# A change to a kernel

A Trainium2 kernel in raw Bass. Each change is traced through the code before it is run; then its result is given, and at the end why.

## The inputs

From the reference program:

~~~python
D_MODEL = 1024
BATCH = 1
SEQ = 256
DEPTH = 1
GRID_W = 64
CTX_LEN = 256
RMS_EPS = 1e-6
N_MOD = 6
NA_HEADS = 8
NA_HEAD_DIM = 64
NA_WIDTH = NA_HEADS * NA_HEAD_DIM
WIN_ROWS = 8
WIN_COLS = 16
NA_QCB = 16
NA_KCB = 32
HG_HEADS = 4
HG_DK = 128
HG_DV = 128
HG_KEY_WIDTH = HG_HEADS * HG_DK
HG_WIDTH = HG_HEADS * HG_DV
HG_CHUNK = 64
GQA_Q_HEADS = 8
GQA_KV_HEADS = 2
GQA_HEAD_DIM = 64
GQA_Q_WIDTH = GQA_Q_HEADS * GQA_HEAD_DIM
GQA_KV_WIDTH = GQA_KV_HEADS * GQA_HEAD_DIM
GQA_BLOCK = 128
ROPE_THETA = 10000.0
N_BRANCHES = 3
BRANCH_W = 512
N_GROUPS = 4
EXPERTS_PER_GROUP = 4
N_EXPERTS = N_GROUPS * EXPERTS_PER_GROUP
TOP_K = 2
EXPERT_HIDDEN = 512
IN_SPLITS = (NA_WIDTH, NA_WIDTH, NA_WIDTH,
             HG_KEY_WIDTH, HG_KEY_WIDTH, HG_KEY_WIDTH, HG_WIDTH, HG_WIDTH,
             GQA_Q_WIDTH, GQA_KV_WIDTH, GQA_KV_WIDTH,
             D_MODEL, D_MODEL, D_MODEL)
kernel_name = 'hybrid_na_hgrn2_gqa_hmoe_dit'
_drawn_inputs = setup_inputs
def setup_inputs(seed: int = 0) -> dict:
    key = jax.random.key(seed)
    ks = iter(jax.random.split(key, 32))
    d = D_MODEL
    def nrm(shape, s):
        return jax.random.normal(next(ks), shape, jnp.float32) * s
    return {
        'x': nrm((BATCH, SEQ, d), 1.0),
        'c': nrm((BATCH, d), 1.0),
        'ctx': nrm((BATCH, CTX_LEN, d), 1.0),
        'c_ctx': nrm((d,), 1.0),
        'w_ada': nrm((DEPTH, d, N_MOD * d), 0.5 * d ** -0.5),
        'b_ada': nrm((DEPTH, N_MOD * d), 0.02),
        'g_mix': 1.0 + nrm((DEPTH, d), 0.1),
        'g_ffn': 1.0 + nrm((DEPTH, d), 0.1),
        'w_in': nrm((DEPTH, d, IN_COLS), d ** -0.5),
        'na_rpb': nrm((DEPTH, NA_HEADS, 2 * WIN_ROWS - 1, 2 * WIN_COLS - 1), 0.1),
        'hg_lb_logits': nrm((DEPTH, 2, HG_KEY_WIDTH), 1.0),
        'hg_norm_g': 1.0 + nrm((DEPTH, HG_DV), 0.1),
        'gqa_qnorm_g': 1.0 + nrm((DEPTH, GQA_HEAD_DIM), 0.1),
        'gqa_knorm_g': 1.0 + nrm((DEPTH, GQA_HEAD_DIM), 0.1),
        'w_branch': nrm((DEPTH, N_BRANCHES, BRANCH_W, d), BRANCH_W ** -0.5),
        'w_out': nrm((DEPTH, d, d), d ** -0.5),
        'w_group_router': nrm((DEPTH, d, N_GROUPS), d ** -0.5),
        'b_group_router': nrm((DEPTH, N_GROUPS), 0.01),
        'w_expert_router': nrm((DEPTH, d, N_EXPERTS), d ** -0.5),
        'b_expert_router': nrm((DEPTH, N_EXPERTS), 0.01),
        'w_exp_gate': nrm((DEPTH, N_EXPERTS, d, EXPERT_HIDDEN), d ** -0.5),
        'w_exp_up': nrm((DEPTH, N_EXPERTS, d, EXPERT_HIDDEN), d ** -0.5),
        'w_exp_down': nrm((DEPTH, N_EXPERTS, EXPERT_HIDDEN, d), EXPERT_HIDDEN ** -0.5),
        'g_final': 1.0 + nrm((d,), 0.1),
    }
def setup_inputs(seed=0):
    import zlib
    import numpy as np
    out = dict(_drawn_inputs(seed))
    spreads = {}
    factors = {'b_ada': 3.642,
     'g_mix': 2.972,
     'na_rpb': 8.0,
     'hg_norm_g': 4.031,
     'gqa_qnorm_g': 8.0,
     'gqa_knorm_g': 8.0,
     'b_group_router': 53.874,
     'b_expert_router': 64.0,
     'g_ffn': 4.481}
    for name, (base, spread) in spreads.items():
        noise = np.random.default_rng([zlib.crc32(name.encode()), seed]).standard_normal(out[name].shape)
        drawn = base * np.exp(spread * noise) if base else spread * noise
        out[name] = jnp.asarray(drawn.astype(out[name].dtype))
    for name, factor in factors.items():
        out[name] = (out[name] * factor).astype(out[name].dtype)
    return out
~~~

## The kernel

This version passes the check below. Parts that the changes do not touch are left out, as marked.

~~~python
import numpy as np
import concourse.bass as bass
from concourse import mybir
from concourse.alu_op_type import AluOpType as ALU
from contextlib import ExitStack
F32 = mybir.dt.float32
I32 = mybir.dt.int32
I8 = mybir.dt.int8
U32 = mybir.dt.uint32
ACT = mybir.ActivationFunctionType
AX = mybir.AxisListType
P = 128
D = 1024
KD = D // P
L = 256
# ... lines 16 to 21 left out
HGH = 4
# ... lines 23 to 37 left out
FRONT = ["ff", "fb", "hq", "hg", "nq", "hi", "nk", "nv", "gq", "gkv"]
# ... lines 39 to 43 left out
RING_SLOTS = (3, 4, 5, 6, 7, 0, 9, 8, 1, 2)
LAP = 2 * len(RING_SLOTS) + 3
# ... lines 46 to 49 left out
SLOT_OF = [n % FSLOTS for n in range(len(FRONT))]
USES = [len([n for n in range(1, len(FRONT)) if SLOT_OF[n] == s]) for s in range(FSLOTS)]
MIXES = 4
# ... lines 53 to 66 stand in the diff
    if name in ("ff", "fb"):
        n = 4
    elif name[:2] in ("br",):
# ... lines 70 to 73 left out
FILLS = [f for g in FRONT if g[:3] != "out" for f in group_fills(g)]
# ... lines 75 to 79 left out
POOLED = (6, 7, 8, 9, 4, 5, 10, 11)
LOOP_SUMS = 6
PARTS = 4
PART_K = KD // PARTS
PARTS_BEHIND = {name: range(4 * i, 4 * i + 4) for i, name in enumerate(("hq", "hg", "nq", "hi", "nk", "nv"))}
PARTS_BEHIND["gq"], PARTS_BEHIND["gate0"] = range(24, 26), range(26, 32)
def fill_no(name, i=0):
    return [f[:2] for f in FILLS].index((name, i))
def multiplied(name):
    return max(n for n, f in enumerate(FILLS) if f[0] == name) + 1
def emptied(n):
    who = FILLS[n][2]
# ... lines 92 to 103 stand in the diff
SHARED += [(f"lev{v}", i) for v in range(LEVELS) for i in range(NT)] + [("s0", i) for i in range(2)]
SHARED += [("lev8", i) for i in range(2)] + [("o", i) for i in range(2)] + [("osq", i) for i in range(2)]
def ada_in_step(i):
    return [POOLED[i]] if 0 <= i < LOOP_SUMS else []
for _i in range(STEPS):
    SHARED += [("ada", g) for g in ada_in_step(_i)]
    if _i == GQA_TURN:
        SHARED += [("gqT", 0), ("gqT", 1), ("gkT", 0)]
    SHARED += [("pT", 2 * _i), ("pT", 2 * _i + 1)]
def shared_no(name, i=0):
    return SHARED.index((name, i))
def build(nc, d):
    ctx = ExitStack()
    with ctx:
        TOTAL = 56470
        sb = ctx.enter_context(nc.sbuf_tensor("sb", [P, TOTAL], F32))
        banks = [ctx.enter_context(nc.psum_tensor(f"bank{i}", [P, 512], F32)) for i in range(8)]
        proj = banks[0:3]
        part_bank = {2: banks[5], 6: banks[2], 7: banks[6], 5: banks[7]}
# ... lines 123 to 126 left out
        def at(start, *dims):
            n = int(np.prod(dims))
            v = sb[:, start:start + n]
            if len(dims) == 2:
                v = v.rearrange("p (a b) -> p a b", b=dims[1])
            if len(dims) == 3:
                v = v.rearrange("p (a b c) -> p a b c", b=dims[1], c=dims[2])
            return v
# ... lines 135 to 147 left out
        gkv = at(A0 + 11264, 4, 256)
        B0 = A0 + 3 * SLOT
        hT = at(B0, KD, 2 * L)
        F0 = B0 + 4096
        T_lat = at(F0, 8, L)
        forget = at(F0, 2, 8, L)
        ada_mix.append(at(F0, KD, 512))
# ... lines 155 to 160 stand in the diff
        gates = at(F0 + 2048, 3 * KD, L)
        o_sb, o_tmp = at(F0, 4, L), at(F0 + 1024, 4, L)
        b_rows = at(F0, 2, 512)
        C0 = F0 + 8192
# ... lines 165 to 170 left out
        AT = at(C0 + 4096, 4, 512)
# ... lines 172 to 188 left out
        gq = at(C0 + 10240, NT, 512)
# ... lines 190 to 225 left out
        sums = keep(32)
# ... lines 227 to 240 left out
        passes_f = keep(1)
        slot_weight = keep(LAST)
# ... lines 243 to 248 stand in the diff
        ada_sum = {g: at(F0 + 4096 + 512 * i, 512) for i, g in enumerate(ROW_GROUPS)}
        ada_sum.update({10: at(C0, 512), 11: at(C0 + 512, 512)})
# ... lines 251 to 253 left out
        places = [[p[:, 512 * b:512 * b + 512] for b in range(4)]
                  for p in places + [spare.rearrange("p t d -> p (t d)"), tables_half]]
        places.append([q[:, 512 * b:512 * b + 512] for q in (at(C0 + 4096, SLOT // 4), quarter) for b in range(2)])
# ... lines 257 to 264 left out
        def sem(name):
            return ctx.enter_context(nc.semaphore(name))
# ... lines 267 to 274 left out
        place_in = [sem(f"place_in{i}") for i in range(LAP)]
        pass_in = [sem(f"pass_in{m}") for m in range(3)]
        ada_in, ada_part_used, ada_summed = [sem("ada_in0"), sem("ada_in1")], sem("ada_part_used"), sem("ada_summed")
        fill_ready = sem("fill_ready")
        out_by = {"act": sem("fill_out_act"), "dve": sem("fill_out_dve"), "sums": sem("fill_out_sums")}
        shared_ready, shared_out = sem("shared_ready"), sem("shared_out")
        rms_ready, rms_root, c_ready = sem("rms_ready"), sem("rms_root"), sem("c_ready")
        h_ready = sem("h_ready")
        sums_ready = sem("operand_sums_ready")
        part_ready, part_copied = sem("part_products_ready"), sem("part_products_copied")
# ... lines 285 to 326 left out
        def wait_emptied(eng, n):
            who, count_ = emptied(n)
            eng.wait_ge(out_by[who], count_)
        def w_part(name, fh, kh):
            w = slot[SLOT_OF[FRONT.index(name)]].rearrange("p (k f) -> p k f", f=512)
            return w[:, 4 * kh:4 * kh + 4, 256 * fh:256 * fh + 256]
# ... lines 333 to 345 stand in the diff
            first, n = u % LAP, 512 * len(b)
            if first < 2 * len(RING_SLOTS):
                start = 2048 * (first % 2) + 512 * b[0]
                return slot[RING_SLOTS[first // 2]][:, start:start + n]
            if first == LAP - 3:
                return spare.rearrange("p t d -> p (t d)")[:, 512 * b[0]:512 * b[0] + n]
            if first == LAP - 2:
# ... lines 353 to 363 left out
        def _(sp):
            def load_blocks(u, b):
                n, kind, h, e = u // 12, u // 4 % 3, u // 2 % 2, u % 2
                row = d["expert_w"][6 * n + 3 * e + kind, :, 2048 * h + 512 * b[0]:2048 * h + 512 * (b[-1] + 1)]
                sp.dma_start(blocks_of(u, b), row).then_inc(place_in[u % LAP], 16)
            def load_unit(u):
                if in_parts(u):
                    load_blocks(u, (0, 1))
                    load_blocks(u, (2, 3))
                else:
                    load_blocks(u, (0, 1, 2, 3))
# ... lines 375 to 385 left out
            for i in range(4):
                sp.dma_start(hT[:, 2 * i:2 * i + 2, :], d["xcT"][:, 2 * i:2 * i + 2, :]).then_inc(x_in[i], 16)
# ... lines 388 to 394 left out
            for n, name in enumerate(FRONT):
                if name == "ff":
                    continue
                if earlier(n):
                    sp.wait_ge(fill_ready, multiplied(FRONT[earlier(n)[-1]]))
                if name == "gate5":
                    sp.wait_ge(pv_out, 2)
                    load_both(0)
# ... lines 403 to 410 stand in the diff
                    sp.wait_ge(gqa_ready, 1)
                    load_unit(LAP - 2)
                    sp.wait_ge(shared_out, shared_no("pT", 2 * STEPS - 1) + 1)
                    sp.wait_ge(pv_out, 4)
                    load_both(2)
                cols = SLOT // 2 if name == "gkv" else SLOT
                s = SLOT_OF[n]
                sp.dma_start(slot[s][:, 0:cols], d["front_w"][n, :, 0:cols]).then_inc(w_in_[s], 16)
                if name == "hq":
                    sp.wait_ge(ones_set, 1)
                    for q in range(2 * NT):
# ... lines 422 to 428 stand in the diff
                        sp.wait_ge(ada_part_used, q - 1)
                    sp.dma_start(ada_part[q % 2], d["ada_w"][q, :, :]).then_inc(ada_in[q % 2], 16)
                if name == "gate2":
# ... lines 432 to 438 stand in the diff
            load_both(5)
            load_both(6)
            sp.wait_ge(out_by["dve"], 12)
# ... lines 442 to 453 left out
            for u in range(LAP + 2, LOADS):
                if (u - LAP) % 2 == 0:
                    wait_half_used((u - LAP) // 2)
# ... lines 457 to 475 left out
        def _(pool):
            steps = [0]
            def link(ins):
                steps[0] += 1
                ins.then_inc(p_step, 1)
                pool.wait_ge(p_step, steps[0])
            pool.wait_ge(small_in, 16)
            for c_, s_, g in ((qcos, qsin, "gqn"), (kcos, ksin, "gkn")):
# ... lines 484 to 486 left out
                last = pool.tensor_tensor(s_, sm("sin"), gs, ALU.mult)
            last.then_inc(g_tab, 1)
# ... lines 489 to 491 left out
            pool.tensor_tensor(x_sums[2], x_part(1, 0), x_sums[1], ALU.subtract)
            pool.tensor_tensor(x_sums[3], x_part(1, 1), x_part(0, 1), ALU.subtract).then_inc(sums_ready, 1)
            def weight_sums(name):
                s = w_sums[name]
                g = FRONT.index(name)
                pool.wait_ge(w_in_[SLOT_OF[g]], 16 * len([m for m in earlier(g) + [g] if m]))
                if name == "nk":
# ... lines 499 to 511 stand in the diff
            pool.wait_ge(c_ready, 1)
            for q in range(PARTS * len(POOLED)):
                if q == 13:
                    weight_sums("hi")
                if q == 16:
                    last_weight_sum("hi")
                if q == 18:
                    weight_sums("nk")
                if q == 21:
                    last_weight_sum("nk")
                if q == 24:
# ... lines 523 to 528 stand in the diff
                    pool.wait_ge(xy_ready, LEVELS + 2)
                if q == 4 * PARTS:
                    pool.wait_ge(shared_out, shared_no("kc", 3) + 1)
                w = ada_part[q % 2].rearrange("p (k c) -> p k c", k=PART_K)
                if 5 <= q < 20:
                    for k in range(PART_K):
                        last = pool.tensor_scalar(w[:, k, :], w[:, k, :], cvec[:, k0 + k, 0:1], None, ALU.mult)
                else:
                    last = pool.tensor_tensor(w, w, cvec[:, k0:k0 + PART_K, 0:1].broadcast_to([P, PART_K, 512]), ALU.mult)
                link(last)
# ... lines 539 to 542 left out
                    ins = pool.tensor_tensor(ada_sum[g], ada_sum[g], w[:, 0, :], ALU.add)
                ins.then_inc(ada_part_used, 1)
# ... lines 545 to 550 stand in the diff
            rk = g_ms[:, 16:24].rearrange("p (a b) -> p a b", b=2).unsqueeze(3).broadcast_to([P, 4, 2, HD])
            q16 = gq.rearrange("p t (h c) -> p (t h) c", c=HD)
            k4 = gkv[:, :, 0:128].rearrange("p t (h c) -> p t h c", c=HD)
            link(pool.tensor_tensor(q16, q16, rq, ALU.mult))
            link(pool.tensor_tensor(k4, k4, rk, ALU.mult))
            for x, rot, c_, s_, nh in ((gq, g_rot, qcos, qsin, NH), (gkv, k_rot, kcos, ksin, 2)):
# ... lines 557 to 565 left out
                    link(pool.tensor_tensor(xh, xh, c_[:, t, :].unsqueeze(1).broadcast_to([P, nh, HD]), ALU.mult))
                    link(pool.tensor_tensor(x[:, t, 0:nh * HD], x[:, t, 0:nh * HD], rot[:, t, :], ALU.add))
# ... lines 568 to 573 stand in the diff
                pool.wait_ge(y_out, 2 * n + 2)
                pool.indirect_dma_start(d["y_rows"][:, :], bass.IndirectOffsetOnAxis(token_rows[:, n:n + 1], 0), y_sb, None,
# ... lines 576 to 590 left out
        def _(act):
            act.dma_start(cvec, d["cvec"]).then_inc(c_in, 16)
            act.dma_start(small[:, 0:SMALL_FIRST], d["small_w"][:, 0:SMALL_FIRST]).then_inc(first_in, 16)
            for k in range(0, KD, 2):
                act.wait_ge(x_in[k // 2], 16)
                act.activation(sq[:, k, :], hT[:, k, :], ACT.Square).then_inc(sq_by["act"], 1)
# ... lines 597 to 603 left out
            for g in range(MIXES):
                act.wait_ge(mix_ready, g + 1)
                if g > 1:
                    act.wait_ge(shared_ready, shared_no("mix", g - 2) + 1)
                act.activation(ada_rows[:, g % 2, :], score[g % 2][:, :], ACT.Copy).then_inc(mix_out, 1)
            act.wait_ge(for_root, 1)
            act.activation(lb_e, lb_e, ACT.Exp).then_inc(rooted, 1)
            def fill(n):
# ... lines 612 to 615 left out
                two = ps[:, :].rearrange("p (a b) -> p a b", a=2)
                done = out_by["act"]
                if name in ("ff", "fb"):
                    act.activation(forget[:, :, 4 * (name == "fb") + i, :], two, ACT.Sigmoid).then_inc(done, 1)
                elif name in ("hq", "hg"):
                    raw, sig = (QR, sig_q) if name == "hq" else (bT, sig_g)
                    act.activation(raw[:, 2 * i:2 * i + 2, :], two, ACT.Copy)
                    act.activation(sig[:, 2 * i:2 * i + 2, :], two, ACT.Sigmoid).then_inc(done, 1)
                elif name == "nq":
                    act.activation(na_q[:, 2 * i:2 * i + 2, :], two, ACT.Copy, scale=QSCALE).then_inc(done, 1)
                elif name == "gq":
# ... lines 627 to 637 stand in the diff
                dst = k_level.rearrange("p h l -> p (h l)").rearrange("p (b s m) -> p b s m", s=2, m=m)
                act.activation(dst, two_halves(A0 + 7168, 3 * HALF, m, HALF), ACT.Copy).then_inc(k_level_ready, 1)
            def copy_first(name):
# ... lines 641 to 648 stand in the diff
            for v in range(LEVELS):
                if 0 < v < LEVELS - 1:
                    level_keys(v + 1)
                if v < 2:
                    fill(fill_no("nq", v))
                if v == 3:
                    copy_first("hi")
# ... lines 656 to 658 left out
            act.wait_ge(shared_out, shared_no("o", 1) + 1)
            act.activation(o_tmp, o_sb, ACT.Square).then_inc(o_sq, 1)
            for i in range(2):
                act.wait_ge(shared_ready, shared_no("osq", i) + 1)
                act.activation(o_tmp[:, 2 * i:2 * i + 2, :],
                               shared[shared_no("osq", i) % 2][:, :].rearrange("p (a b) -> p a b", a=2),
                               ACT.Sqrt, bias=sm("eps"), scale=1.0 / P).then_inc(shared_out, 1)
            for i in range(STEPS):
                for e in range(2):
                    act.wait_ge(max_ready, 2 * i + e + 1)
                    if i:
                        act.wait_ge(shared_ready, shared_no("pT", 2 * i - 2 + e) + 1)
                    act.activation(probs[:, e, :], score[e][:, :], ACT.Exp, bias=nmax[:, 2 * i + e:2 * i + e + 1],
# ... lines 672 to 681 stand in the diff
            act.activation(stat[:, 4:5], sm("eps"), ACT.Sqrt)
            for t in range(NT):
# ... lines 684 to 702 left out
            act.activation(x_nat[:, 1, :], x_nat[:, 1, :], ACT.Copy, scale=x1_inv[:, 1:2]).then_inc(xn_ready, 1)
# ... lines 704 to 707 left out
            def pair(n):
                act.wait_ge(gate_ready, n + 1)
                act.wait_ge(he_ready, n)
                act.activation(sl, banks[2][:, :], ACT.Silu).then_inc(silu_ready, 1)
                act.wait_ge(turned, n + 1)
                act.wait_ge(down_ready, 2 * n)
                act.activation(heT, banks[6][:, :].rearrange("p (a b) -> p a b", b=P), ACT.Copy).then_inc(heT_ready, 1)
# ... lines 715 to 749 left out
        def _(pe):
            def take_slot(n):
                pe.wait_ge(w_in_[SLOT_OF[n]], 16 * len([m for m in earlier(n) + [n] if m]))
            def lhs(w, k, c, width=512):
                return w[:, k * width + c:k * width + c + P]
            def fill(n, ks=range(KD)):
                name, i, _ = FILLS[n]
                ps = banks[BANK_OF[n]]
                before = [m for m in range(n) if BANK_OF[m] == BANK_OF[n]]
                if before and ks[0] == 0:
# ... lines 760 to 765 stand in the diff
                    take_slot(g)
# ... lines 767 to 773 stand in the diff
                                            start=(k == 0), stop=(k == KD - 1))
                elif name == "gq":
                    for k in range(KD):
                        ins = pe.matmul(ps[:, :], hT[:, k, i * P:(i + 1) * P], w[:, k * 512:(k + 1) * 512],
                                        start=(k == 0), stop=(k == KD - 1))
                elif name == "gkv":
# ... lines 780 to 784 left out
                elif name[:2] == "br":
                    b = int(name[2])
                    src = (aT, bT, cT)[b]
# ... lines 788 to 791 left out
                elif name[:3] == "out":
                    for k in ks:
                        if name == "out0" and i == 0 and k % 2 == 0:
                            pe.wait_ge(out_by["dve"], 8 + k // 2 + 1)
                        ins = pe.matmul(ps[:, :], yT[:, k, i * P:(i + 1) * P], w[:, k * 512:(k + 1) * 512],
                                        start=(k == 0), stop=(k == KD - 1))
                if ks[-1] < KD - 1:
                    return
# ... lines 800 to 809 stand in the diff
                take_slot(FRONT.index(name))
                if name == "hi":
                    wait_emptied(pe, fill_no("nq", 0))
                    pe.wait_ge(mix_out, MIXES)
                if name == "nk":
                    pe.wait_ge(out_by["sums"], sums_no("hi", 4))
                if name == "nv":
                    wait_emptied(pe, fill_no("nk"))
                part_product(name, 1, w_part(name, 0, 0), x_part(0, 0))
            def fourth(name):
                pe.wait_ge(sums_ready, 1)
                if name == "hi":
                    wait_emptied(pe, fill_no("nq", 1))
                if name == "nk":
                    wait_emptied(pe, fill_no("hi"))
# ... lines 825 to 827 left out
            def sixth(name):
                pe.wait_ge(sums_ready, operand_no(name, 2))
                part_product(name, 6, w_sums[name][1], x_sums[1])
            def seventh(name):
                pe.wait_ge(sums_ready, operand_no(name, 3))
                part_product(name, 7, w_part(name, 1, 0), x_sums[3])
            def fifth(name):
                part_product(name, 5, w_sums[name][0], x_sums[0])
            def third(name):
# ... lines 837 to 842 stand in the diff
                return shared[n % 2]
            def level(v):
                pe.wait_ge(xy_ready, v + 1)
                pe.wait_ge(k_level_ready, v)
                for t in range(NT):
                    ps = take_shared(shared_no(f"lev{v}", t))
# ... lines 849 to 874 left out
            def ctx_state():
                pe.wait_ge(shared_out, shared_no("kc", 3) + 1)
                wait_emptied(pe, fill_no("hi"))
# ... lines 878 to 887 left out
            def outputs():
                pe.wait_ge(xy_ready, LEVELS + 2)
                pe.wait_ge(shared_out, shared_no("lev8", 1) + 1)
# ... lines 891 to 909 left out
            def turn_gqa_queries():
                pe.wait_ge(gqa_ready, 1)
                for i in range(2):
                    ps = take_shared(shared_no("gqT", i))
                    for r in range(2):
                        for t in range(NT):
                            src = gq[:, t, (2 * i + r) * P:(2 * i + r + 1) * P]
# ... lines 917 to 923 left out
            def ada_turn(g):
                pe.wait_ge(ada_summed, POOLED.index(g) + 1)
                ps = take_shared(shared_no("ada", g))
                src = ada_place(g)
# ... lines 928 to 949 left out
            def values(i):
                kind, t, c = UNITS[i]
                if i == 0:
                    wait_emptied(pe, fill_no("nv"))
                pe.wait_ge(shared_out, shared_no("pT", 2 * i + 1) + 1)
# ... lines 955 to 1051 left out
            wait_emptied(pe, fill_no("nq", 1))
            pe.wait_ge(out_by["sums"], sums_no("nv", 3))
            for i in range(STEPS):
                if i == 2 * 4:
                    pe.wait_ge(shared_out, shared_no("gkT") + 1)
# ... lines 1057 to 1060 left out
                    values(i - 1)
                if i == GQA_TURN:
# ... lines 1063 to 1068 stand in the diff
            pe.wait_ge(pv_out, 2)
            fill(fill_no("br0", 0))
            values(STEPS - 1)
            for b in range(3):
                if b == 1:
                    pe.wait_ge(b_ready, 1)
                elif b == 2:
# ... lines 1076 to 1084 left out
            def turn_tokens(t, h):
                pe.wait_ge(x1_ready, 2 * t + h + 1)
                if t == 0 and h == 0:
                    pe.wait_ge(shared_out, len(SHARED))
# ... lines 1089 to 1157 left out
            for i, g in enumerate(POOLED[LOOP_SUMS:]):
                pe.wait_ge(ada_summed, LOOP_SUMS + i + 1)
                pe.matmul(banks[4 + i][:, :], ones, ada_sum[g], start=True, stop=True).then_inc(row5_ready, 1)
# ... lines 1161 to 1202 left out
            def take_half(q):
                for u in (2 * q, 2 * q + 1):
                    pe.wait_ge(place_in[u % LAP], landed(u))
# ... lines 1206 to 1223 left out
            def gate(n, weights_at, q=None):
                pe.wait_ge(silu_ready, n)
                two_experts(banks[2], weights_at, KD, h_sb, q=q, n=n).then_inc(gate_ready, 1)
            def up(n, weights_at, q=None):
                pe.wait_ge(he_ready, n)
                two_experts(banks[3], weights_at, KD, h_sb, q=q).then_inc(up_ready, 1)
# ... lines 1230 to 1235 left out
            def down(n, i, weights_at, q=None):
# ... lines 1237 to 1239 left out
                two_experts(banks[4 + i], weights_at, KH, heT, q=q).then_inc(down_ready, 1)
# ... lines 1241 to 1288 left out
        def _(dve):
            steps = [0]
            def link(ins):
                steps[0] += 1
                ins.then_inc(v_step, 1)
                dve.wait_ge(v_step, steps[0])
# ... lines 1295 to 1299 left out
            for k in range(1, KD, 2):
                dve.wait_ge(x_in[k // 2], 16)
                dve.tensor_tensor(sq[:, k, :], hT[:, k, :], hT[:, k, :], ALU.mult).then_inc(sq_by["dve"], 1)
            dve.wait_ge(rms_root, 1)
            link(dve.reciprocal(rstd_row, rstd_row))
            def add_ada(g):
                n = shared_no("ada", g)
                ps = shared_wait(n)
                if g in ROW_GROUPS:
# ... lines 1309 to 1311 left out
                    dst = row2[:, 512 * r:512 * r + 512]
                    dve.tensor_tensor(dst, ps[:, :], b_rows[:, r, :], ALU.add).then_inc(shared_out, 1)
                else:
                    parts, dst = ps[:, :].rearrange("p (c q) -> p c q", c=4), mod[:, 4 * g:4 * g + 4, 0]
                    dve.tensor_reduce(dst, parts, AX.X, ALU.add).then_inc(shared_out, 1)
            b_ada = sm("b_ada")
            dve.wait_ge(first_in, 16)
            for g in range(MIXES):
# ... lines 1320 to 1322 left out
                parts = shared_wait(shared_no("mix", g))[:, :].rearrange("p (c q s) -> p c s q", c=4, q=4)[:, :, 0:2, :]
                dve.tensor_reduce(mod[:, ks, :], parts[:, 0:2], AX.X, ALU.add)
                link(dve.tensor_reduce(mod[:, KD + MIX_K * g:KD + MIX_K * g + MIX_K, :], parts[:, 2:4], AX.X, ALU.add))
                dve.sem_inc(shared_out, 1)
# ... lines 1327 to 1339 left out
            dve.tensor_tensor(lb_e, lg, lg, ALU.subtract).then_inc(for_root, 1)
# ... lines 1341 to 1345 left out
            for dr in range(2):
                name = ("ff", "fb")[dr]
                for h in range(HGH):
                    j = dr * 4 + h
                    dve.wait_ge(out_by["act"], emptied(fill_no(name, h))[1])
# ... lines 1351 to 1357 left out
                for h in range(HGH):
                    j = dr * 4 + h
                    dst = kcn[:, j, :]
# ... lines 1361 to 1372 left out
            dve.wait_ge(out_by["act"], emptied(fill_no("hq", 1))[1])
# ... lines 1374 to 1377 left out
            def shared_copy(n, dst):
                dve.tensor_copy(dst, shared_wait(n)[:, :]).then_inc(shared_out, 1)
# ... lines 1380 to 1382 left out
            dve.wait_ge(out_by["act"], emptied(fill_no("hg", 1))[1])
            dve.tensor_tensor(bT, bT, sig_g, ALU.mult).then_inc(silu_hg, 1)
            def products(v):
                for t in range(NT):
                    n = shared_no(f"lev{v}", t)
                    ps = shared_wait(n)[:, :].rearrange("p (h t) -> p h t", h=HGH)
                    dst = AT[:, t, :].rearrange("p (h t) -> p h t", h=HGH)
                    if v == 0:
                        m = ident.unsqueeze(1).broadcast_to([P, HGH, P])
                        dve.tensor_tensor(dst, ps, m, ALU.mult).then_inc(shared_out, 1)
                    else:
                        m = masks[:, v - 1, :].unsqueeze(1).broadcast_to([P, HGH, P])
                        dve.wait_ge(shared_out, n - 1)
                        dve.copy_predicated(dst, m, ps).then_inc(shared_out, 1)
            def join(v):
# ... lines 1398 to 1403 left out
                left = pairs[:, :, 0:1].broadcast_to([P, nb, m])
                right = pairs[:, :, 1:2].broadcast_to([P, nb, m])
# ... lines 1406 to 1414 left out
            T_of = [at(F0, 2048)]
            for v in range(1, LEVELS):
                size = 2048 >> v
# ... lines 1418 to 1444 stand in the diff
                products(v)
# ... lines 1446 to 1448 left out
                if v == 4:
                    sums_of_first("hi")
                    sums_of_seventh("hi")
# ... lines 1452 to 1471 left out
            def o_reciprocal(i):
                dve.wait_ge(shared_out, shared_no("osq", i) + 1)
                half = o_tmp[:, 2 * i:2 * i + 2, :]
                dve.reciprocal(half, half).then_inc(o_rec, 1)
# ... lines 1476 to 1484 left out
            def gqa_squares():
                wait_emptied(dve, fill_no("gkv", 1))
# ... lines 1487 to 1514 left out
            def values_out(k):
                dve.wait_ge(pv_ready, 4 * (k + 1))
                dst = (aT if k < 2 else cT)[:, :, (k % 2) * P:(k % 2 + 1) * P]
                dve.tensor_copy(dst, pv_bank[:, :].rearrange("p (c q) -> p c q", c=4)).then_inc(pv_out, 1)
            for i in range(STEPS):
                if i == G_STEP + 1:
                    gqa_norms()
                maxima(i)
# ... lines 1523 to 1528 stand in the diff
                    shared_copy(shared_no("gkT"), gkT)
                if i < 3:
                    (o_reciprocal_0, o_reciprocal_1, o_scaled)[i]()
                if i:
                    if i % 4 == 0:
                        values_out(i // 4 - 1)
# ... lines 1535 to 1540 stand in the diff
            dve.wait_ge(shared_out, shared_no("ada", POOLED[LOOP_SUMS - 1]) + 1)
            link(dve.tensor_tensor(mod[:, 24:40, 0], mod[:, 24:40, 0], b_ada[:, 24:40], ALU.add))
# ... lines 1543 to 1638 left out
            dve.tensor_tensor(r_d, e_best[:, :, 1], e_best[:, :, 0], ALU.subtract).then_inc(gexp_in, 1)
# ... lines 1640 to 1684 left out
            def gated(n):
# ... lines 1686 to 1688 left out
                dve.tensor_tensor(he, sl, banks[3][:, :], ALU.mult).then_inc(he_ready, 1)
            def turned_out(n):
                dve.wait_ge(turn_ready, n - (LAST - 1))
                dve.tensor_copy(ST_now, banks[7][:, 0:NT * P].rearrange("p (t c) -> p t c", t=NT)).then_inc(cutT_ready, 1)
# ... lines 1693 to 1695 left out
            def scattered(n, products=range(2 * NT)):
                for b in products:
# ... lines 1698 to 1700 left out
                    dve.tensor_tensor(y, y, banks[(0, 1, 7, 2)[b]][:, :], ALU.add).then_inc(scat_out, 1)
# ... lines 1702 to 1737 left out
            for i in range(2):
                dve.wait_ge(row5_ready, i + 1)
                part = row5[:, 512 * i:512 * i + 512]
                dve.tensor_tensor(part, part, banks[4 + i][:, :], ALU.add).then_inc(row5_out, 1)
# ... lines 1742 to 1824 left out
def level_masks():
    i = np.arange(P)
    out = np.zeros((P, LEVELS - 1, P), np.int8)
    for v in range(LEVELS - 1):
        m = 1 << v
        same = (i[:, None] // (2 * m)) == (i[None, :] // (2 * m))
        right = (i // m) % 2 == 1
# ... lines 1832 to 1839 left out
    for half in range(2):
# ... lines 1841 to 1851 left out
def kernel(**inputs):
# ... lines 1853 to 1866 left out
    gate = weight_slots(part["gate"])
# ... lines 1868 to 1923 left out
~~~

## The check

Each version is built for the chip and then run in the instruction-level simulator with its race detector on. The run must end, and the outputs must be finite and agree with the reference within bounds. A version can fail by a data race, a semaphore race, a deadlock, NaN or inf, wrong values, a read of memory that it has not written, or a refusal by the build. The simulator fills memory that was never written with NaN and refuses most reads of bytes that still belong to an earlier tile.

## Change 1, to the kernel above

~~~diff
--- before.py
+++ after.py
@@ -53,14 +53,15 @@
 MIX_K = KD // MIXES
 def earlier(n):
     return [m for m in range(n) if SLOT_OF[m] == SLOT_OF[n]]
-SEVEN = ("hi", "nk", "nv")
+GATES = tuple(f"gate{i}" for i in range(6))
+SEVEN = ("hi", "nk", "nv") + GATES
 PRODUCTS = 6
-def product_no(name, last):
-    return PRODUCTS * SEVEN.index(name) + last
+def product_no(name, m):
+    return PRODUCTS * SEVEN.index(name) + ((2, 4, 1, 6, 7, 5) if name in GATES else (1, 4, 2, 6, 7, 5)).index(m) + 1
 def sums_no(name, last):
     return 7 * SEVEN.index(name) + last
 def operand_no(name, last):
-    return 1 + 4 * SEVEN.index(name) + last
+    return 1 + (name in GATES) + 4 * SEVEN.index(name) + last
 def group_fills(name):
     if name in SEVEN:
         return [(name, 0, "sums")]
@@ -92,12 +93,14 @@
     return who, (7 if who == "sums" else 1) * sum(f[2] == who for f in FILLS[:n + 1])
 UNITS = [(k, t, c) for k in ("na", "gq") for t in range(NT) for c in range(4)]
 STEPS = len(UNITS)
-FILLER = [n for n in range(fill_no("gq"), fill_no("br0"))]
+FILLER = [n for n in range(fill_no("gq"), fill_no("gate0"))]
 FILLER_AT = {i: [] for i in range(STEPS)}
 for _i, _n in enumerate(FILLER):
-    FILLER_AT[_i * STEPS // len(FILLER)].append(_n)
+    FILLER_AT[_i].append(_n)
 G_STEP = [i for i in range(STEPS) if fill_no("gkv", 1) in FILLER_AT[i]][0]
-GATE_FILLS = fill_no("gate5", 1)
+GATE_FILLS = fill_no("gate5")
+def gate_at(i):
+    return GATES[(i - len(FILLER)) // 2], (i - len(FILLER)) % 2
 LEVELS = 8
 GQA_TURN = 2 * 4 - 1
 SHARED = [("mix", g) for g in range(MIXES)] + [("kc", i) for i in range(4)]
@@ -155,6 +158,7 @@
         sq = at(F0 + SLOT, KD, 512)
         F_ctx = at(F0 + 2048, 8, L)
         w_sums = {"hi": [at(A0 + 1024 * i, 4, L) for i in range(2)]}
+        x_half_sums = [at(F0 + 8192 + 2048 + 512 * i, 4, P) for i in range(4)]
         w_sums["nk"] = w_sums["nv"] = [at(F0 + 2048 + 1024 * i, 4, L) for i in range(2)]
         Kc = at(F0 + 4096, 8, L)
         kcn = at(F0 + 6144, 8, L)
@@ -243,6 +247,8 @@
         SW_now, ST_now = at(C0 + 6144, NT, P), at(C0 + 6144 + NT * P, NT, P)
         x1_inv = keep(2)
         spare = keep(NT * D, NT, D)
+        for g in GATES:
+            w_sums[g] = [spare[:, i, :].rearrange("p (k f) -> p k f", f=256) for i in range(2)]
         xT = [[at(C0 + 6144, 4, P), at(C0 + 6656, 4, P)],
               [at(C0 + 6144, 4, P), at(C0 + 5120, 4, P)]]
         ada_part = [spare[:, i, :] for i in range(2)]
@@ -333,13 +339,21 @@
         def x_part(kh, th):
             return hT[:, 4 * kh:4 * kh + 4, L * th:L * th + L]
         def out_part(name, fh, th):
+            if name in GATES:
+                c = 4 * GATES.index(name) + 2 * fh
+                return gates[:, c:c + 2, P * th:P * th + P]
             if name == "nk":
                 return na_k[:, 2 * fh:2 * fh + 2, L * th:L * th + L]
             return (v_hg if name == "hi" else na_v)[:, 2 * th:2 * th + 2, 256 * fh:256 * fh + 256]
-        def product_bank(name, m):
-            if m in part_bank:
-                return part_bank[m]
-            return banks[(m == 4) != (name != "hi")]
+        def x_half(kh, th):
+            return hT[:, 4 * kh:4 * kh + 4, P * th:P * th + P]
+        def product_out(name, m):
+            if name in GATES:
+                b, h = {1: (0, 0), 5: (0, 1), 3: (0, 0), 2: (1, 0), 4: (1, 1), 6: (2, 0), 7: (2, 1)}[m]
+                ps = banks[b][:, L * h:L * h + L]
+            else:
+                ps = (part_bank[m] if m in part_bank else banks[(m == 4) != (name != "hi")])[:, :]
+            return ps.rearrange("p (a b) -> p a b", a=2)
         def ada_place(g):
             return ada_sum[g]
         def blocks_of(u, b):
@@ -403,8 +417,6 @@
                     load_both(1)
                     sp.wait_ge(shared_out, shared_no("ada", POOLED[LOOP_SUMS - 1]) + 1)
                     load_unit(8)
-                    sp.wait_ge(ada_summed, len(POOLED))
-                    load_unit(LAP - 3)
                 if name == "out0":
                     load_both(3)
                     sp.wait_ge(routes_ready, 1)
@@ -422,7 +434,7 @@
                         sp.dma_start(d["y_rows"][q * P:q * P + P, :].rearrange("p (a b) -> p a b", b=256),
                                      zeros.unsqueeze(1).broadcast_to([P, 4, 256])).then_inc(rows_cleared, 16)
                 if name == "gkv":
-                    sp.wait_ge(part_ready, product_no("nv", 6))
+                    sp.wait_ge(part_ready, product_no("nv", 5))
                     sp.dma_start(na_bias, d["na_bias"]).then_inc(bias_in, 16)
                 for q in PARTS_BEHIND.get(name, ()):
                     if q > 1:
@@ -432,7 +444,9 @@
                     sp.wait_ge(b_ready, 1)
                     sp.dma_start(b_rows, d["b_rows"][:, 0:2, :]).then_inc(brow_in, 16)
                     sp.dma_start(row5.rearrange("p (a b) -> p a b", a=2), d["b_rows"][:, 2:4, :]).then_inc(row5_in, 16)
+                if name == "br2":
                     sp.dma_start(x_nat, d["x_nat"]).then_inc(xnat_in, 16)
+                    load_unit(LAP - 3)
             sp.wait_ge(out_by["dve"], 4)
             load_unit(9)
             sp.wait_ge(fill_ready, multiplied("br2"))
@@ -499,13 +513,15 @@
                     pool.wait_ge(kc_ready, 1)
                 if name == "nv":
                     pool.wait_ge(fill_ready, multiplied("nk"))
+                if name in GATES[1:]:
+                    pool.wait_ge(part_ready, product_no(SEVEN[SEVEN.index(name) - 1], 5))
                 pool.tensor_tensor(s[0], w_part(name, 1, 0), w_part(name, 1, 1), ALU.add).then_inc(sums_ready, 1)
                 pool.wait_ge(sums_ready, operand_no(name, 1))
                 pool.tensor_tensor(s[1], s[0], w_part(name, 0, 0), ALU.subtract).then_inc(sums_ready, 1)
                 pool.tensor_tensor(w_part(name, 1, 0), w_part(name, 0, 0), w_part(name, 1, 0), ALU.subtract)\
                     .then_inc(sums_ready, 1)
             def last_weight_sum(name):
-                pool.wait_ge(part_ready, product_no(name, 3))
+                pool.wait_ge(part_ready, product_no(name, 2))
                 pool.wait_ge(sums_ready, operand_no(name, 3))
                 pool.tensor_tensor(w_part(name, 0, 1), w_part(name, 0, 1), w_sums[name][1], ALU.subtract)\
                     .then_inc(sums_ready, 1)
@@ -523,6 +539,12 @@
                     weight_sums("nv")
                 if q == 26:
                     last_weight_sum("nv")
+                if q == 28:
+                    pool.wait_ge(shared_out, shared_no("o", 1) + 1)
+                    link(pool.tensor_tensor(x_half_sums[0], x_half(0, 1), x_half(0, 0), ALU.subtract))
+                    link(pool.tensor_tensor(x_half_sums[1], x_half(1, 1), x_half_sums[0], ALU.subtract))
+                    pool.tensor_tensor(x_half_sums[2], x_half(1, 0), x_half_sums[1], ALU.subtract)
+                    pool.tensor_tensor(x_half_sums[3], x_half(1, 1), x_half(0, 1), ALU.subtract).then_inc(sums_ready, 1)
                 g, k0 = POOLED[q // PARTS], q % PARTS * PART_K
                 pool.wait_ge(ada_in[q % 2], 16 * (q // 2 + 1))
                 if q == LOOP_SUMS * PARTS:
@@ -545,6 +567,8 @@
                 pool.wait_ge(ada_part_used, q + 1)
                 if q % PARTS == PARTS - 1:
                     pool.sem_inc(ada_summed, 1)
+            weight_sums(GATES[0])
+            last_weight_sum(GATES[0])
             pool.wait_ge(g_tab, 1)
             pool.wait_ge(g_rec, 1)
             rq = g_ms[:, 0:16].unsqueeze(2).broadcast_to([P, 16, HD])
@@ -568,6 +592,9 @@
             kx = gkv[:, NT:4, 0:128].rearrange("p t (h c) -> p t h c", c=HD)
             gk = sm("gkn").unsqueeze(1).unsqueeze(1).broadcast_to([P, 2, 2, HD])
             pool.tensor_tensor(kx, kx, gk, ALU.mult).then_inc(gqa_ready, 1)
+            for name in GATES[1:]:
+                weight_sums(name)
+                last_weight_sum(name)
             pool.wait_ge(rows_cleared, 16 * 2 * NT)
             for n in range(LAST):
                 pool.wait_ge(token_rows_ready, 2 * n + 2)
@@ -627,11 +654,6 @@
                     act.activation(gq[:, i, :], ps[:, :], ACT.Copy).then_inc(done, 1)
                 elif name == "gkv":
                     act.activation(gkv[:, 2 * i:2 * i + 2, :], two, ACT.Copy).then_inc(done, 1)
-                elif name[:4] == "gate":
-                    c = 4 * int(name[4:]) + 2 * i
-                    if c == 0:
-                        act.wait_ge(shared_out, shared_no("s0", 1) + 1)
-                    act.activation(gates[:, c:c + 2, :], two, ACT.Copy).then_inc(done, 1)
             def level_keys(v):
                 m = 1 << (v - 1)
                 act.wait_ge(xy_ready, v + 1)
@@ -641,8 +663,7 @@
                 act.wait_ge(part_ready, product_no(name, 1))
                 if name == "nv":
                     act.wait_ge(silu_hg, 2)
-                act.activation(out_part(name, 0, 0), product_bank(name, 1)[:, :].rearrange("p (a b) -> p a b", a=2),
-                               ACT.Copy).then_inc(part_copied, 1)
+                act.activation(out_part(name, 0, 0), product_out(name, 1), ACT.Copy).then_inc(part_copied, 1)
             for n in range(fill_no("nq")):
                 fill(n)
             level_keys(1)
@@ -672,10 +693,12 @@
                                    accum_out=sums[:, 2 * i + e:2 * i + e + 1]).then_inc(exp_ready, 1)
                 for n in FILLER_AT[i]:
                     fill(n)
+                if i >= len(FILLER) and gate_at(i)[1] == 0:
+                    copy_first(gate_at(i)[0])
                 if i == G_STEP:
                     act.wait_ge(for_root, 2)
                     act.activation(g_ms, g_ms, ACT.Sqrt, bias=sm("eps"), scale=1.0 / HD).then_inc(rooted, 1)
-            act.wait_ge(out_by["act"], emptied(GATE_FILLS)[1])
+            act.wait_ge(out_by["sums"], emptied(GATE_FILLS)[1])
             for b in range(3):
                 act.activation(gates[:, b * KD:(b + 1) * KD, :], gates[:, b * KD:(b + 1) * KD, :],
                                ACT.Sigmoid).then_inc(sig_gates, 1)
@@ -760,6 +783,8 @@
                     wait_emptied(pe, before[-1])
                 if name == "gq":
                     wait_emptied(pe, fill_no("nv"))
+                if (name, i) == ("br0", 0):
+                    wait_emptied(pe, GATE_FILLS)
                 g = FRONT.index(name)
                 w = slot[SLOT_OF[g]]
                 if i == 0:
@@ -767,7 +792,7 @@
                 if name == "fb":
                     for k in range(KD):
                         ins = pe.matmul(ps[:, :], lhs(w, k, i * P), hT[:, k, :], start=(k == 0), stop=(k == KD - 1))
-                elif name in ("hq", "hg", "nq") or name[:4] == "gate":
+                elif name in ("hq", "hg", "nq"):
                     for c in range(2):
                         for k in range(KD):
                             ins = pe.matmul(ps[:, c * L:(c + 1) * L], lhs(w, k, (2 * i + c) * P), hT[:, k, 0:L],
@@ -800,10 +825,10 @@
                 ins.then_inc(fill_ready, 1)
             def part_product(name, m, w, x):
                 for c in range(2):
-                    o = product_bank(name, m)[:, c * L:(c + 1) * L]
+                    o = product_out(name, m)[:, c, :]
                     for k in range(4):
                         own = slice(c * P, (c + 1) * P)
-                        left, right = (w[:, k, own], x[:, k, :]) if name == "nk" else (x[:, k, own], w[:, k, :])
+                        left, right = (x[:, k, own], w[:, k, :]) if name in ("hi", "nv") else (w[:, k, own], x[:, k, :])
                         ins = pe.matmul(o, left, right, start=(k == 0), stop=(k == 3))
                 ins.then_inc(fill_ready if m == 3 else part_ready, 1)
             def first(name):
@@ -837,6 +862,27 @@
                 pe.wait_ge(sums_ready, operand_no(name, 4))
                 pe.wait_ge(part_copied, SEVEN.index(name) + 1)
                 part_product(name, 3, w_part(name, 0, 1), x_part(1, 1))
+            def gate_first_half(name):
+                g = GATES.index(name)
+                take_slot(FRONT.index(name))
+                if g == 0:
+                    wait_emptied(pe, fill_no("gkv", 1))
+                else:
+                    pe.wait_ge(out_by["sums"], sums_no(name, 0) - 3)
+                part_product(name, 2, w_part(name, 0, 1), x_half(1, 0))
+                pe.wait_ge(sums_ready, operand_no(name, 0))
+                part_product(name, 4, w_part(name, 1, 1), x_half_sums[2])
+                pe.wait_ge(out_by["sums"], sums_no(name, 0))
+                part_product(name, 1, w_part(name, 0, 0), x_half(0, 0))
+            def gate_second_half(name):
+                pe.wait_ge(sums_ready, operand_no(name, 2))
+                part_product(name, 6, w_sums[name][1], x_half_sums[1])
+                pe.wait_ge(sums_ready, operand_no(name, 3))
+                part_product(name, 7, w_part(name, 1, 0), x_half_sums[3])
+                pe.wait_ge(part_copied, SEVEN.index(name) + 1)
+                part_product(name, 5, w_sums[name][0], x_half_sums[0])
+                pe.wait_ge(sums_ready, operand_no(name, 4))
+                part_product(name, 3, w_part(name, 0, 1), x_half(1, 1))
             def take_shared(n):
                 if n >= 2:
                     pe.wait_ge(shared_out, n - 1)
@@ -1063,6 +1109,9 @@
                     turn_gqa_queries()
                 for n in FILLER_AT[i]:
                     fill(n)
+                if i >= len(FILLER):
+                    name, half = gate_at(i)
+                    (gate_first_half, gate_second_half)[half](name)
                 if i == GQA_TURN:
                     turn_gqa_keys()
                 turn_probs(i)
@@ -1418,27 +1467,26 @@
                 T_of.append(at(C0 if v % 2 else F0, size))
             T_of.append(at(C0, 2048 >> LEVELS))
             out_sums = out_by["sums"]
-            def add_product(name, step, m, at_product, dst, src):
-                if m == 3:
+            def add_product(name, step, m, dst, src):
+                if m == 3 or (m == 5 and name in GATES):
                     dve.wait_ge(fill_ready, multiplied(name))
                 else:
-                    dve.wait_ge(part_ready, product_no(name, at_product))
+                    dve.wait_ge(part_ready, product_no(name, 7 if m == 6 and name in GATES else m))
                 if step > 1:
                     dve.wait_ge(out_sums, sums_no(name, step - 1))
-                ps = product_bank(name, m)[:, :].rearrange("p (a b) -> p a b", a=2)
-                dve.tensor_tensor(out_part(name, *dst), ps, out_part(name, *src), ALU.add).then_inc(out_sums, 1)
+                dve.tensor_tensor(out_part(name, *dst), product_out(name, m), out_part(name, *src), ALU.add).then_inc(out_sums, 1)
             def sums_of_first(name):
                 dve.wait_ge(part_copied, SEVEN.index(name) + 1)
-                add_product(name, 1, 6, 4, (0, 1), (0, 0))
-                add_product(name, 2, 2, 3, (0, 0), (0, 0))
+                add_product(name, 1, 6, (0, 1), (0, 0))
+                add_product(name, 2, 2, (0, 0), (0, 0))
             def sums_of_seventh(name):
-                add_product(name, 3, 7, 5, (1, 1), (0, 1))
-                add_product(name, 4, 4, 2, (1, 0), (1, 1))
+                add_product(name, 3, 7, (1, 1), (0, 1))
+                add_product(name, 4, 4, (1, 0), (1, 1))
             def sums_of_fifth(name):
-                add_product(name, 5, 5, 6, (1, 1), (1, 1))
-                add_product(name, 6, 5, 6, (0, 1), (0, 1))
+                add_product(name, 5, 5, (1, 1), (1, 1))
+                add_product(name, 6, 5, (0, 1), (0, 1))
             def sum_of_third(name):
-                add_product(name, 7, 3, 7, (0, 1), (0, 1))
+                add_product(name, 7, 3, (0, 1), (0, 1))
             dve.wait_ge(masks_in, 16)
             products(0)
             for v in range(1, LEVELS):
@@ -1523,6 +1571,9 @@
                 normalise(i)
                 for g in ada_in_step(i):
                     add_ada(g)
+                if i >= len(FILLER) and gate_at(i)[1] == 1:
+                    sums_of_first(gate_at(i)[0])
+                    sums_of_seventh(gate_at(i)[0])
                 if i == GQA_TURN:
                     for q in range(2):
                         shared_copy(shared_no("gqT", q), gqT[:, 2 * q:2 * q + 2, :].rearrange("p a b -> p (a b)"))
@@ -1535,6 +1586,9 @@
                     dve.wait_ge(pv_ready, i)
                 for e in range(2):
                     shared_copy(shared_no("pT", 2 * i + e), probsT[:, e, :])
+                if i >= len(FILLER) and gate_at(i)[1] == 1:
+                    sums_of_fifth(gate_at(i)[0])
+                    sum_of_third(gate_at(i)[0])
                 if i == G_STEP:
                     gqa_squares()
             values_out(3)
~~~

### Trace

1. Hunks in order.
- `SEVEN` gains six gates; `product_no`, `operand_no` are re-indexed.
- `FILLER` stops before gate0, one fill per step; `GATE_FILLS` and `gate_at` are set.
- `x_half_sums` at F0+10240 (C0+2048), 4×512 columns; gate `w_sums` in `spare[:, 0]` and `spare[:, 1]`.
- `out_part`, `x_half`, `product_out`: gates use half-banks of banks 0, 1, 2.
- SP: `load_unit(LAP - 3)` and the `x_nat` load move to br2; the `ada_summed` wait goes.
- Pool: half sums at q 28, gate weight sums, a `part_ready` wait.
- ACT: gate fill removed with its `s0` wait; `copy_first` for gates; final wait on `out_by["sums"]`.
- PE: br0 wait, `part_product` operands, two gate halves, loop calls.
- DVE: `add_product` waits, gate sums in the loop.

2. Schedule. STEPS = 2·2·4 = 16. FILLER is gq 0,1 and gkv 0,1, so steps 0 to 3 and G_STEP = 3. Step 4 gives gate0 half 0, step 5 gate0 half 1, step 9 gate2 half 1, step 15 gate5 half 1. All twelve halves are covered.

3. `sums_ready`: 1 for `x_sums`, 4 each for hi, nk, nv gives 13; the q 28 increment makes 14. `operand_no("gate0", 0)` = 1+1+12 = 14; gate0's last is 18, which is `operand_no("gate1", 0)`; gate5's last is 38. Pool alone increments, and its nv sums (q 24, 26) precede q 28, so each count has one meaning.

4. `part_ready`: the tuple (2,4,1,6,7,5) equals the PE order in `gate_first_half` and `gate_second_half`; product 3 increments `fill_ready`. gate0's product 2 is 19, its 5 is 24. For hi, (1,4,2,6,7,5) gives 1→1, 4→2, 2→3, 6→4, 7→5, 5→6, exactly the old positions. nv's 5 equals the old `product_no("nv", 6)`. Closed.

5. Are the values right? Taking W as (fh, kh) blocks: s0 = w10+w11, s1 = s0−w00, new w10 = w00−w10, new w01 = w01−s1. `x_half_sums`: T1 = x01−x00, T2 = x11−T1, −T4 = x10−T2, T3 = x11−x01. The sums give (0,0) = M1+M2, (0,1) = M1+M6+M5+M3, (1,0) = M1+M6+M7−(w11·T4), (1,1) = M1+M6+M7+M5: Winograd's form. In-place w10 is read by product 7 only after operand 3; w01 is rewritten only after `part_ready` for product 2; products 1 and 4 read blocks never rewritten. Shapes: `product_out` is [P,2,128], `w[:, k, own]` 128×128, `x_half` 128×128, `gates[:, c:c+2, P*th:...]` [P,2,128]. They agree.

6. Bank hazards. Products 1, 5, 3 lie in bank 0; 2, 4 in bank 1; 6, 7 in bank 2. The Trainium skill says two engines on one bank and quadrant collide even at disjoint columns. ACT reads M1 in bank 0; the PE's next bank-0 write, product 5, waits `part_copied`. DVE's M5 read waits `fill_ready`, so product 3 has also ended. DVE's M6 read waits for 7. M2 and M4 are read after product 7, hence after 4. Closed within a gate.

7. Between gates: the next product 2 (bank 1) waits `sums_no(name, 0) - 3`, step 4 of the previous gate, whose reads of banks 1 and 2 are steps 1 to 4. Product 1 (bank 0) waits all seven. gate0 waits gkv 1's emptying. br0 waits 7·9 = 63. PE accumulation groups within a bank are serial, so a `start` that clears the bank's bits harms no open group.

8. Does gate `w_sums` in `spare` meet `ada_part`? The Pool loop ends each q with `pool.wait_ge(ada_part_used, q + 1)`, and q 31 had waited for its DMA; `weight_sums(GATES[0])` follows. From gate1 on, `product_no(previous, 5)` covers PE reads of both sums (6 and 5). Pool's own read of s1 in `last_weight_sum` is covered by the later `operand_no(name, 1)` wait before s1 is overwritten. The ring load into `spare` now sits at br2.

9. Does br2 really follow gate5? FSLOTS is in left-out lines, but `fill_ready` waits are by slot. Slot 0 is handed to `load_both(5)` after br2's multiplication, and slot 3 is loaded already at gate5, which fits three front slots: gates 10 to 15, br2 18, whose predecessor is 15, gate5. Its `fill_ready` is product 3, after every gate product and Pool sum. Then `spare` and `x_half_sums` are free. The location of `x_nat` is left out; its delay fits an overlap with C0+2048.

10. `x_half_sums` at C0+2048 to C0+4096: `ada_sum` 10 and 11 end at C0+1024 and `AT` starts at C0+4096. Earlier tenants are in left-out lines; the q 28 wait on `o` 1 comes after levels and outputs. Links order sums 0 and 1; the third has no own increment, but the fourth follows it on the same in-order Pool with the same partition split. No printed line breaks this.

11. Removed `s0` wait: product 4 waits 14, which follows `shared_out` for `o` 1, later than `s0`; ACT's first gate copy waits product 1 after that. Gates from c = 8 cover `ada_sum` at F0+4096; gate2 begins at step 8, after `ada_turn` in steps 0 to 5 on the PE queue and its DVE copies.

12. Deadlock. Step 4: product 4 needs Pool q 28, which needs ada parts 26 and 27 from SP behind gate0's load; that load waits only nv's slot. Pool then waits gate0's product 2, issued at step 4 before any gqa wait. Pool finishes gqa using `g_rec` from DVE step 4; PE wants `gqa_ready` at step 7. gate1's weight sums come after gqa, while the first PE wait for them is in step 7, after `turn_gqa_queries`.

13. Step 7: DVE does gate1's first sums before copying gqT. The PE second half needs Pool and step 6's ACT copy, not those copies; keys come after. Fifth sums stand after pT copies, and product 3 precedes `turn_probs`. Step 6 product 1 needs DVE's end of step 5, reached without step 6. Step 15 ends without values(15). No cycle.

14. Forecast: every printed count and bank order closes. The riskiest new accesses are the `spare` and C0+2048 reuses, closed by `ada_part_used` and by gate5's `fill_ready` at br2; remaining doubt is left-out layout around C0+2048. A pass is expected.

Verdict before the run: it passes the check (chance of passing: 80 in 100).

### Result

The version passed the check. It also gave the right result on a Trainium2 chip.

## Why change 1 passed

A near version failed with a data race:

~~~text
PsumBankConflict: PSUM bank conflict (core 0): DVE READ(bank2) and the earlier PE WRITE(bank2) both use PSUM bank 2, partitions 0-31, and nothing orders them: the earlier instruction is PE instruction #735 and engine DVE is only synchronized with PE instructions through #727.
Prior Instruction I-2114 :  PE Matmult out=[dt.float32@bank2_set+384:[[512, 128], [1, 128]]] in=[dt.float32@sb_set+40832:[[56470, 128], [1, 128]], dt.float32@sb_set+6016:[[56470, 128], [1, 128]]] start_tensor_calc=False stop_tensor_calc=True tile_size=(128, 128) tile_position=(0, 0)  update:S[part_products_ready]++1
[cut]
~~~

From that version to this one:

~~~diff
--- before.py
+++ after.py
@@ -1469,8 +1469,8 @@
             out_sums = out_by["sums"]
             def add_product(name, step, m, dst, src):
-                if m == 3:
+                if m == 3 or (m == 5 and name in GATES):
                     dve.wait_ge(fill_ready, multiplied(name))
                 else:
-                    dve.wait_ge(part_ready, product_no(name, m))
+                    dve.wait_ge(part_ready, product_no(name, 7 if m == 6 and name in GATES else m))
                 if step > 1:
                     dve.wait_ge(out_sums, sums_no(name, step - 1))
~~~

Seven products of a gate share three banks: `{1: (0, 0), 5: (0, 1), 3: (0, 0), 2: (1, 0), 4: (1, 1), 6: (2, 0), 7: (2, 1)}`. The easiest break is DVE reading one half of a bank while PE still writes the other half. PE issues product 7 right after product 6, and both lie in bank 2.

In the near version the M6 read waited for `product_no(name, m)`, that is product 6 alone. The message fits: PE #735 writes at `bank2_set+384`, the second 128 columns of product 7's half, and carries the `part_products_ready` increment. DVE is synchronized only through #727, eight matmuls earlier, and one product is 2·4 = 8 matmuls.

This version waits with `7 if m == 6 and name in GATES else m`. The same hunk sends M5 to `fill_ready`, which product 3 increments, so both bank-0 writes end before M5 is read. The message does not name that pair.

The deciding rule, that two engines collide on one bank and quadrant even at disjoint columns, comes from the PSUM skill page, and the message applies it. The remaining order holds by printed lines: product 5 waits `part_copied` for ACT's M1 read, the next gate waits `sums_no(name, 0) - 3` before bank 1 and `sums_no(name, 0)` before bank 0.

The trace in hindsight. Step 6 decided it: it took the collision rule at disjoint columns and closed bank 2 by the wait for product 7, bank 0 by `part_copied` and `fill_ready`. The recounts agree: 14, 18 and 38 for `sums_ready`, 19 and 24 for `part_ready`, 63 before br0, and step 4 of the previous gate for the `- 3` wait.

Step 9 inferred three front slots and the place of `x_nat` from left-out lines. Step 10 left the earlier tenants of C0+2048 open. Step 12 placed `g_rec` by a left-out body. The pass settles these doubts for this simulator run, and the right result on a chip supports it there.

To carry over. When partial products are packed two to a PSUM bank, check that each read by another engine waits for the last matmul issued into that bank before it, not only for the product being read.
